# A change to a kernel

A Trainium2 kernel in raw Bass. Each change is traced through the code before it is run; then its result is given, and at the end why.

## The inputs

From the reference program:

~~~python
D_MODEL = 1024
BATCH = 1
SEQ = 512
DEPTH = 2
HEAD_DIM = 64
ROPE_THETA = 10000.0
NORM_EPS = 1e-6
BLOCK = 128
A_HEADS = 6
IDX_HEADS = 8
IDX_DIM = 64
TOPK_MAX = 256
B_GROUPS = ((128, 1), (512, 4), (2048, 16))
B_HEADS_PER_GROUP = 4
B_HEADS = B_HEADS_PER_GROUP * len(B_GROUPS)
C_HEADS = 8
C_KV_HEADS = 2
C_WINDOW = 128
N_BRANCHES = 3
D_FF = 4 * D_MODEL
IN_WIDTHS = (A_HEADS * HEAD_DIM, HEAD_DIM, HEAD_DIM,
             IDX_HEADS * IDX_DIM, IDX_DIM, IDX_HEADS,
             B_HEADS * HEAD_DIM, B_HEADS * HEAD_DIM, B_HEADS * HEAD_DIM,
             C_HEADS * HEAD_DIM, C_KV_HEADS * HEAD_DIM, C_KV_HEADS * HEAD_DIM,
             N_BRANCHES * D_MODEL)
IN_WIDTH = sum(IN_WIDTHS)
SB_HEADS = 4
MLA_HEADS = 4
RWKV_HEADS = 8
SB_WIDTH = SB_HEADS * HEAD_DIM
MLA_WIDTH = MLA_HEADS * HEAD_DIM
RWKV_WIDTH = RWKV_HEADS * HEAD_DIM
MIX_WIDTH = SB_WIDTH + MLA_WIDTH + RWKV_WIDTH
MLA_Q_LORA = 192
MLA_KV_LORA = 128
MLA_NOPE_DIM = 64
MLA_ROPE_DIM = 32
def setup_inputs(seed=0):
    out = dict(first_inputs(seed))
    for name, value in second_inputs(seed + 1).items():
        if name != "x":
            out[name + "_2"] = value
    return out
def setup_inputs(seed=0):
    import zlib
    import numpy as np
    out = dict(_drawn_inputs(seed))
    spreads = {}
    factors = {'idx_k_norm': 3.262,
     'sinks': 8.0,
     'mla_q_norm_2': 8.0,
     'mla_kv_norm_2': 8.0,
     'rwkv_w2_2': 3.809,
     'rwkv_a0_2': 6.695,
     'rwkv_gn_g_2': 8.0,
     'rwkv_gn_b_2': 8.0,
     'ffn_conv_b_2': 8.0}
    for name, (base, spread) in spreads.items():
        noise = np.random.default_rng([zlib.crc32(name.encode()), seed]).standard_normal(out[name].shape)
        drawn = base * np.exp(spread * noise) if base else spread * noise
        out[name] = __import__('jax').numpy.asarray(drawn.astype(out[name].dtype))
    for name, factor in factors.items():
        out[name] = (out[name] * factor).astype(out[name].dtype)
    return out
~~~

## The kernel

This version passes the check below. Parts that the changes do not touch are left out, as marked.

~~~python
from contextlib import ExitStack
import numpy as np
import concourse.bass as bass
from concourse import mybir
F32 = mybir.dt.float32
F32R = mybir.dt.float32r
I32 = mybir.dt.int32
ALU = mybir.AluOpType
ACT = mybir.ActivationFunctionType
AX_X = mybir.AxisListType.X
P = 128
L = 512
D = 1024
DC = D // P
TB = L // P
DEPTH = 2
HD = 64
A_HEADS, IDX_HEADS, B_GROUP_HEADS, C_HEADS = 6, 8, 4, 8
# ... lines 19 to 21 left out
NEG = -1.0e30
TAKEN = -3.0e38
ALPHA = float((2 * DEPTH) ** 0.25)
T_IK, T_AQ, T_AK, T_IQ, T_BQ, T_BK, T_CQ, T_CK = 0, 1, 4, 5, 9, 15, 21, 25
N_QK = 27
# ... lines 27 to 40 left out
P1_ATTN, P1_MLP, P1_IK, P1_SINK, P1_FINAL, P1_NSINK = 0, 8, 16, 17, 25, 40
N_P1 = 33
C1_INV, C1_SIGN, C1_ID, C1_ONE, C1_BLK, C1_CAUSAL, C1_WIN, C1_DIL = 0, 1, 2, 130, 258, 386, 514, 770
C1_DIL16 = C1_DIL + 4 * L
# ... lines 45 to 47 left out
QW = NOPE + RD
# ... lines 49 to 70 left out
    def up(self, instruction, by=1):
        instruction.then_inc(self.sem, by)
        self.n += by
        return self.sem, self.base + self.n
class Banks:
    def __init__(self, start=0, count=8):
        self.fills, self.at, self.next, self.count = [start] * 8, {}, 0, count
    def plan(self, name):
        b = self.next
        self.next = (b + 1) % self.count
        self.fills[b] += 1
        self.at[name] = (b, self.fills[b], 0)
    def plan_body(self, names, times):
        at = []
        before = list(self.fills)
# ... lines 86 to 94 left out
def build(nc, d, debug=False, stop=None):
    ctx = ExitStack()
    with ctx:
# ... lines 98 to 102 left out
        def sb(name, shape, dt=F32):
# ... lines 104 to 109 left out
        cst = place("cst", 4096, 4800)
        prm = place("prm", 8896, 200)
        small = place("small", 9096, 64)
        ctx.enter_context(nc.sbuf_tensor("fence", [P, ROOM], F32))
        ps = ctx.enter_context(nc.psum_tensor("ps", [P, 8, L], F32))
# ... lines 115 to 124 left out
        for turn, names in enumerate((SHARED + EVEN, SHARED + ODD)):
# ... lines 126 to 130 left out
        sems, full, read, landed, S, act_own, dve_own, loaded = sets[0]
# ... lines 132 to 140 left out
        causal = cst[:, C1_CAUSAL:C1_CAUSAL + P]
        u_hi, u_lo = place("u_hi", 9160, DC, L, dt=F32R), place("u_lo", 13256, DC, L, dt=F32R)
        qk = place("qk", 34488, N_QK, L)
# ... lines 144 to 151 left out
        pt = place("pt", 31176, 2, 1536)
        score = place("score", 7176, 3, L)
# ... lines 154 to 167 left out
        def banks_counted(sy):
            for b in range(8):
                sy.sem_inc(read[b], 1)
                sy.sem_inc(full[b], 1)
        def come_ahead(sy):
            for j in range(2):
                sy.sem_inc(landed[j], 16)
        def bank_to_fill(pe, jobs, name, it=None):
            b, n, per = jobs.at[name]
            if per:
                pe.wait_ge(read[b], it * per + (n - 1))
            elif n > 1:
                pe.wait_ge(read[b], n - 1)
            return b
        def bank_filled(eng, jobs, name, it=None):
            b, n, per = jobs.at[name]
            eng.wait_ge(full[b], it * per + n if per else n)
            return b
        def read_of(jobs, name, it=None):
            b, n, per = jobs.at[name]
            return read[b], (it * per + n if per else n)
# ... lines 189 to 219 left out
        def token_inverse(dve, jobs, name, own, roots=1, eps=1e-6):
            b = bank_filled(dve, jobs, name)
            nc.vector.tensor_scalar(token_cols, ps[:, b, 0:2 * TB:2], 1.0 / D, eps, ALU.mult, ALU.add).then_inc(read[b], 1)
            dve.wait_ge(S["root"], roots)
            dve.wait_ge(*own.up(nc.vector.reciprocal(token_cols, token_cols)))
            nc.vector.tensor_copy(flat[:, :, :], token_cols.unsqueeze(2).to_broadcast([P, TB, P])).then_inc(S["spread"], 1)
        def token_turn(pe, last_read=None):
# ... lines 227 to 231 left out
            m.then_inc(S["turned"], 1)
# ... lines 233 to 257 left out
        def norm_apply(dve, gain, r, x, dst=None, lo=False):
# ... lines 259 to 278 left out
        def split_w_hi(act, W, k, count, width=2048):
            raw, hi, lo = W
            nc.scalar.activation(hi[:, k % 2, 0:width], raw[:, k % raw.shape[1], 0:width], ACT.Copy).then_inc(S["w_hi"], 1)
# ... lines 282 to 299 left out
        def dense_tile(pe, jobs, name, W, k, half, first_wait=None, it=None, x=None, first=0):
# ... lines 301 to 304 left out
            for c in range(DC):
                if first_wait is not None:
# ... lines 307 to 317 left out
        def w1_pieces(layer, i):
# ... lines 319 to 321 left out
            if k >= S1_V:
                first = i if i % 2 else i - 1
                to = WA_raw[:, i % 4, :].rearrange("p (k c) -> p k c", c=512)
                rows = slice((i - first) * DC // 2, (i - first + 1) * DC // 2)
# ... lines 326 to 334 left out
        def fetch_next(sy, layer):
            sy.dma_start(prm[:, 0:N_P1], d["prm1"][layer:layer + 1].rearrange("a p c -> p (a c)")).then_inc(S["ahead"], 16)
# ... lines 337 to 351 left out
        def fetch_next2(sy, layer, room):
            sy.wait_ge(S["kept_prm"], 1)
            sy.dma_start(prm[:, 0:N_P2], d["prm2"][layer:layer + 1].rearrange("a p c -> p (a c)")).then_inc(S["ahead"], 16)
# ... lines 355 to 373 left out
        jobs = Banks()
        jobs.plan("sum")
        with nc.Block() as block:
            @block.sync
            def _(sy):
                sy.dma_start(swp[:, 0, :].bitcast(I32), d["pos"]).then_inc(landed[0], 16)
                sy.dma_start(cst[:, 0:C1_ID], d["cst1"][:, 0:C1_ID]).then_inc(landed[0], 16)
                for c in range(DC):
                    sy.dma_start(h[:, c, :], d["x"][c]).then_inc(loaded, 16)
                sy.dma_start(cst[:, C1_ID:C1_CAUSAL], d["cst1"][:, C1_ID:C1_CAUSAL]).then_inc(landed[1], 16)
                fetch_next(sy, 0)
                sy.dma_start(cst[:, C1_CAUSAL:N_C1], d["cst1"][:, C1_CAUSAL:N_C1]).then_inc(landed[2], 16)
# ... lines 386 to 396 left out
            def _(dve, jobs=jobs):
# ... lines 398 to 407 left out
                for dst, quarter in ((sin, 0.0), (cos, 0.25)):
# ... lines 409 to 423 left out
                    nc.vector.tensor_scalar(dst, dst, -3.1415925, None, ALU.max).then_inc(S["rope_arg"], 1)
# ... lines 425 to 428 left out
                nc.vector.tensor_scalar(sin, sin, cst[:, C1_SIGN:C1_SIGN + 1], None, ALU.mult).then_inc(dve_own, 1)
            @block.scalar
            def _(act, jobs=jobs):
                def wave(n, dst):
                    act.wait_ge(S["rope_arg"], n + 1)
                    nc.scalar.activation(dst, dst, ACT.Sin).then_inc(S["rope_sin"], 1)
# ... lines 435 to 443 left out
        for layer in range(DEPTH):
# ... lines 445 to 489 left out
            with nc.Block() as block:
# ... lines 491 to 500 left out
                def _(pe, jobs=jobs):
# ... lines 502 to 513 left out
                    def values(i, s):
                        for kh in range(2):
                            slab_ready(pe, i + kh)
                            w_hi, w_lo = (w.rearrange("p (k c) -> p k c", c=512)[:, :, 0:V_WIDTH[s]]
                                          for w in (WA_hi[:, (i + kh) % 3, :], WA_lo[:, (i + kh) % 4, :]))
                            for tb in range(TB):
                                b = bank_to_fill(pe, jobs, ("v", s, tb)) if kh == 0 else jobs.at["v", s, tb][0]
                                tok = slice(tb, L, TB) if s == 1 else slice(tb * P, (tb + 1) * P)
                                for k in range(DC // 2):
                                    c = kh * DC // 2 + k
                                    m = product3(ps[:, b, 0:V_WIDTH[s]], u_hi[:, c, tok], u_lo[:, c, tok], w_hi[:, k, :], w_lo[:, k, :],
                                                 c == 0, c == DC - 1)
                                if kh == 1:
                                    m.then_inc(full[b], 1)
                                elif (s, tb) == (0, TB - 1):
                                    m.then_inc(S["v_half"], 1)
                                if (s, kh, tb) == (0, 0, 0):
                                    b = bank_to_fill(pe, jobs, "ik_sum")
                                    pe.wait_ge(S["ik_squared"], 1)
                                    nc.tensor.matmul(ps[:, b, :], blk, iksq, start=True, stop=True).then_inc(full[b], 1)
                    def index(b, hp):
                        if b == 1:
                            pe.wait_ge(S["roped"], 1 + TILES.index(T_IQ + hp))
                        for e in range(2):
                            bank = bank_to_fill(pe, jobs, ("index", b, 2 * hp + e))
                            r = slice(HD * e, HD * e + HD)
                            nc.tensor.matmul(ps[:, bank, 0:(b + 1) * P], qk[r, T_IQ + hp, b * P:(b + 1) * P],
                                             qk[r, T_IK, 0:(b + 1) * P], start=True, stop=True).then_inc(full[bank], 1)
# ... lines 542 to 555 left out
                def _(act, jobs=jobs):
                    act.sem_inc(S["w_hi"], AHEAD)
# ... lines 558 to 567 left out
                    def index(b, hp):
                        for e in range(2):
# ... lines 570 to 573 left out
                            nc.scalar.activation(rel[:, e, 0:(b + 1) * P], ps[:, bank, 0:(b + 1) * P], ACT.Relu,
                                                 scale=HD ** -0.5).then_inc(read[bank], 1)
                    for i, k in enumerate(SLABS):
                        if i in VPAIR:
# ... lines 578 to 583 left out
                            for tb in range(TB):
# ... lines 585 to 587 left out
                                else:
# ... lines 589 to 592 left out
                                    nc.scalar.activation(iw[:, tb, :], ps[:, b, at + 3 * HD:at + 3 * HD + IDX_HEADS], ACT.Copy,
                                                         scale=IDX_HEADS ** -0.5).then_inc(read[b], 1)
# ... lines 595 to 617 left out
                def _(dve, jobs=jobs):
# ... lines 619 to 624 left out
                    def rope(i, t, src, done):
                        dve.wait_ge(S["swapped"], 4 * (i + 1))
                        nc.vector.tensor_tensor(qk[:, t, :], src, cos, ALU.mult).then_inc(*done[:2])
                        dve.wait_ge(*own.up(nc.vector.tensor_tensor(halves[:, i % 2, :], halves[:, i % 2, :], sin, ALU.mult)))
                        dve.wait_ge(done[0], done[2])
                        if t in SHARED_TILE:
                            lower, upper = slice(0, HD), slice(HD, P)
                            for to, row, frm in ((SHARED_TILE[t], upper, upper), (SHARED_TILE[t], lower, upper), (t, upper, lower)):
                                dve.wait_ge(*own.up(nc.vector.tensor_tensor(qk[row, to, :], qk[frm, t, :], halves[frm, i % 2, :],
# ... lines 634 to 642 left out
                    def index(b, hp):
                        w = (b + 1) * P
                        for e in range(2):
# ... lines 646 to 654 left out
                            else:
                                dve.wait_ge(S["iscored"], i)
                                nc.vector.scalar_tensor_tensor(score[:, b - 1, 0:w], rel[:, e, 0:w], iw[:, b, hd:hd + 1],
                                                               score[:, b - 1, 0:w], ALU.mult, ALU.add).then_inc(S["iscored"], 1)
                        if hp == IDX_HEADS // 2 - 1:
                            dve.wait_ge(S["iscored"], IDX_HEADS * b)
                            dve.wait_ge(*own.up(nc.vector.tensor_tensor(score[:, b - 1, b * P:w], score[:, b - 1, b * P:w],
                                                                        causal, ALU.add)))
                    def topk():
                        for b in range(1, TB):
                            row = score[:, b - 1, 0:(b + 1) * P]
                            for _ in range(TOPK // 8):
                                yield b
                                dve.wait_ge(*own.up(nc.vector.max(out=small[:, 32:40], in_=row)))
                                dve.wait_ge(*own.up(nc.vector.match_replace(out=row, in_to_replace=small[:, 32:40],
                                                                            in_values=row, imm_value=TAKEN)))
                            dve.wait_ge(*own.up(nc.vector.tensor_scalar(row, row, TAKEN / 2, NEG, ALU.is_gt, ALU.mult)))
# ... lines 672 to 675 left out
                    nc.vector.tensor_scalar(rstd, ps[:, b, :], 1.0 / HD, 1e-6, ALU.mult, ALU.add).then_inc(read[b], 1)
# ... lines 677 to 683 left out
                    for n, t in enumerate(TILES):
                        if n < 2:
                            continue
# ... lines 687 to 689 left out
                        for _ in range(2 + n % 2):
                            if row is not None and n - 1 >= INDEX_AT[row * IDX_HEADS // 2 - 1]:
                                row = next(picks, None)
                    while row is not None:
                        row = next(picks, None)
            close_block()
            b_units = [("B", j, r) for r in range(TB) for j in range(B_GROUP_HEADS // 2)]
            c_units = [("C", j, b) for b in range(TB) for j in range(C_HEADS // 2)]
            a_units = [("A", j, b) for b in range(TB) for j in range(A_HEADS // 2)]
            units = []
            for i, unit in enumerate(b_units):
                units += [unit, *c_units[2 * i:2 * i + 2], *a_units[3 * i // 2:3 * (i + 1) // 2]]
            def unit_width(unit):
                br, hd, b = unit
                return 6 * P if br == "B" else min(b + 1, 2) * P if br == "C" else (b + 1) * P
            def steps():
                for k in range(len(units) + 5):
                    yield [k - lag if 0 <= k - lag < len(units) else None for lag in (0, 1, 3, 4, 5)]
            FIRST = 1024
            BY_DVE = [k for k, unit in enumerate(units) if unit[0] == "B" or k >= len(units) - 2]
            SHARED = [k for k in BY_DVE if units[k][0] == "B"]
            def heads_of_dve(k):
                return 0 if k not in BY_DVE else 1 if k in SHARED else 2
            def heads_of_pool(k):
                return 2 - heads_of_dve(k)
            def turned(k):
# ... lines 716 to 731 stand in the diff
            def half(hd):
                return slice(HD * (hd % 2), HD * (hd % 2) + HD)
            def exps(k):
                return sc[k % 4], unit_width(units[k])
            def per_unit(at, k):
                return small[:, at + 2 * (k % 4):at + 2 * (k % 4) + 2]
            MIN_AT, DEN_AT, INV_AT, SINK_AT, PART_AT = 0, 8, 16, 24, 32
            def turn_done(eng, jobs, k):
                bank, n, _ = jobs.at["pt", k, len(turned(k)) - 1]
                eng.wait_ge(full[bank], n)
            with nc.Block() as block:
                @block.sync
                def _(sy, jobs=jobs):
                    last_b = max(k for k, unit in enumerate(units) if unit[0] == "B")
                    for e in range(2):
                        bank, n, _ = jobs.at["logits", last_b, 1, e]
                        sy.wait_ge(full[bank], n)
                    fetch_ahead(sy, WC[0], d["w1"], S1_MERGE, SLOT)
                @block.tensor
                def _(pe, jobs=jobs):
                    def logits(k):
# ... lines 753 to 758 stand in the diff
                                if br == "A":
                                    nc.tensor.matmul(ps[:, bank, 0:w], qk[r, T_AQ + j, b * P:(b + 1) * P],
                                                     qk[r, T_AK, 0:w], start=True, stop=True).then_inc(full[bank], 1)
                                elif br == "C":
# ... lines 763 to 778 stand in the diff
                        for part, cs in enumerate(turned(k)):
                            last, mine = cs[-1] // n, heads_of_dve(k)
                            if mine:
                                pe.wait_ge(S["scaled_dve"], sum(map(heads_of_dve, range(k))) + min(last + 1, mine))
                            if last >= mine:
                                pe.wait_ge(S["scaled"], sum(map(heads_of_pool, range(k))) + last + 1 - mine)
                            bank = bank_to_fill(pe, jobs, ("pt", k, part))
                            for c in cs:
                                out, src = ps[:, bank, (c % 4) * P:(c % 4 + 1) * P], x[:, c // n, c % n * P:(c % n + 1) * P]
                                m = nc.tensor.transpose(out, src, ident)
                            m.then_inc(full[bank], 1)
                    def values(k):
                        br, j, b = units[k]
                        n = unit_width(units[k]) // P
                        for part in range(len(turned(k))):
                            pe.wait_ge(*read_of(jobs, ("pt", k, part)))
                        bank = bank_to_fill(pe, jobs, ("o", k))
                        for c in range(n):
                            for e in range(2):
                                hd = 2 * j + e
                                if br == "A":
                                    v = av[:, c, :]
                                elif br == "C":
                                    v = cv[:, b + 1 - n + c, hd // 4 * HD:(hd // 4 + 1) * HD]
                                elif c < 4:
                                    v = bv[:, c, hd * HD:(hd + 1) * HD]
                                else:
                                    v = bv[:, b, (4 * (c - 3) + hd) * HD:(4 * (c - 3) + hd + 1) * HD]
# ... lines 807 to 819 stand in the diff
                        b, m, _ = jobs.at["o", k - 2]
                        eng.wait_ge(full[b], m)
                    cs = turned(k)[part]
                    return bank, pt[:, k % 2, cs[0] * P:(cs[-1] + 1) * P], ps[:, bank, 0:len(cs) * P]
                def pt_by_dve(k):
                    return units[k][0] == "B"
                @block.scalar
                def _(act, jobs=jobs):
                    for s0, s1, s2, s3, s4 in steps():
                        if s1 is not None:
                            k = s1
                            x, w = exps(k)
                            act.wait_ge(S["row_min"], k + 1)
                            if units[k][0] == "C":
                                nc.scalar.activation(per_unit(SINK_AT, k), per_unit(SINK_AT, k), ACT.Exp)
                            for e in range(2):
                                nc.scalar.activation(x[:, e, 0:w], x[:, e, 0:w], ACT.Exp, bias=per_unit(MIN_AT, k)[:, e:e + 1],
                                                     scale=-1.0, accum_out=per_unit(DEN_AT, k)[:, e:e + 1]).then_inc(S["exped"], 1)
                        if s4 is not None:
                            k = s4
                            bank = bank_filled(act, jobs, ("o", k))
                            tile, cols = o_place(units[k])
                            nc.scalar.activation(o_hi[:, tile, cols], ps[:, bank, 0:P], ACT.Copy).then_inc(S["o_kept"], 1)
                        if s2 == len(units) - 4:
                            act.wait_ge(S["ahead"], 32)
                            nc.scalar.activation(WC[1][:, 0, 0:FIRST], WC[0][:, 0, 0:FIRST], ACT.Copy).then_inc(S["first_hi"], 1)
                        if s2 is not None and not pt_by_dve(s2):
                            for part in range(len(turned(s2))):
                                bank, dst, src = pt_copy(act, jobs, s2, part)
                                nc.scalar.activation(dst, src, ACT.Copy).then_inc(read[bank], 1)
                @block.gpsimd
                def _(pool, jobs=jobs):
                    for k in range(len(units)):
                        x, w = exps(k)
                        if not heads_of_pool(k):
                            continue
                        pool.wait_ge(S["den_ready"], k + 1)
                        for e in range(heads_of_dve(k), 2):
                            nc.gpsimd.tensor_scalar(x[:, e, 0:w], x[:, e, 0:w], per_unit(INV_AT, k)[:, e:e + 1], None, ALU.mult)\
                              .then_inc(S["scaled"], 1)
                @block.vector
                def _(dve, jobs=jobs):
                    own = Signal(dve_own)
                    dve.wait_ge(*own.up(nc.vector.tensor_scalar(prm[:, P1_NSINK:P1_NSINK + C_HEADS],
                                                                prm[:, P1_SINK:P1_SINK + C_HEADS], -1.0, None, ALU.mult)))
                    for s0, s1, s2, s3, s4 in steps():
                        if s0 is not None:
                            k = s0
                            br, j, b = units[k]
                            x, w = exps(k)
                            if k >= 4:
                                turn_done(dve, jobs, k - 4)
                            mn = per_unit(MIN_AT, k)
                            part0, part1 = (small[:, PART_AT + 4 * (k % 2) + 2 * i:PART_AT + 4 * (k % 2) + 2 * i + 2] for i in range(2))
                            if br == "B":
                                mask = [cst[:, C1_DIL + b * L:C1_DIL + (b + 1) * L], cst[:, C1_DIL16:C1_DIL16 + 256]]
                            elif br == "C":
                                mask = [cst[:, C1_WIN + 256 - w:C1_WIN + 256]]
                            else:
                                mask = [causal if b == 0 else score[:, b - 1, 0:w]]
                            for part, m in enumerate(mask):
                                n = m.shape[1]
                                for e in range(2):
                                    bank = bank_filled(dve, jobs, ("logits", k, part, e))
                                    out = (mn if br == "A" else part1 if part else part0)[:, e:e + 1]
                                    i = nc.vector.tensor_tensor_reduce(out=x[:, e, part * L:part * L + n], in0=ps[:, bank, 0:n], in1=m,
                                                                       scale=-(HD ** -0.5), scalar=-NEG, op0=ALU.add, op1=ALU.min,
                                                                       accum_out=out)
                                    i.then_inc(read[bank], 1)
                            for part in range(len(mask)):
                                for e in range(2):
                                    dve.wait_ge(*read_of(jobs, ("logits", k, part, e)))
                            if br == "B":
                                nc.vector.tensor_tensor(mn, part0, part1, ALU.min).then_inc(S["row_min"], 1)
                            elif br == "C":
                                sink = slice(2 * j, 2 * j + 2)
                                dve.wait_ge(*own.up(nc.vector.tensor_tensor(mn, part0, prm[:, P1_NSINK:P1_NSINK + C_HEADS][:, sink],
                                                                            ALU.min)))
                                nc.vector.tensor_tensor(per_unit(SINK_AT, k), mn, prm[:, P1_SINK:P1_SINK + C_HEADS][:, sink],
                                                        ALU.add).then_inc(S["row_min"], 1)
                            else:
                                dve.sem_inc(S["row_min"], 1)
                        if s4 is not None:
                            k = s4
                            bank = bank_filled(dve, jobs, ("o", k))
                            tile, cols = o_place(units[k])
                            dve.wait_ge(S["o_kept"], k + 1)
                            nc.vector.tensor_tensor(o_lo[:, tile, cols], ps[:, bank, 0:P], o_hi[:, tile, cols].bitcast(F32),
                                                    ALU.subtract).then_inc(read[bank], 1)
                        if s2 is not None and pt_by_dve(s2):
                            for part in range(len(turned(s2))):
                                bank, dst, src = pt_copy(dve, jobs, s2, part)
                                nc.vector.tensor_copy(dst, src).then_inc(read[bank], 1)
                        if s1 is not None:
                            k = s1
                            den = per_unit(DEN_AT, k)
                            dve.wait_ge(S["exped"], 2 * (k + 1))
                            if units[k][0] == "C":
                                dve.wait_ge(*own.up(nc.vector.tensor_tensor(den, den, per_unit(SINK_AT, k), ALU.add)))
                            nc.vector.reciprocal(per_unit(INV_AT, k), den).then_inc(S["den_ready"], 1)
                            if k in BY_DVE:
                                x, w = exps(k)
                                dve.wait_ge(S["den_ready"], k + 1)
                                for e in range(heads_of_dve(k)):
                                    nc.vector.tensor_scalar(x[:, e, 0:w], x[:, e, 0:w], per_unit(INV_AT, k)[:, e:e + 1], None, ALU.mult)\
                                      .then_inc(S["scaled_dve"], 1)
                            if k == len(units) - 1:
                                dve.wait_ge(S["first_hi"], 1)
                                nc.vector.tensor_tensor(WC[2][:, 0, 0:FIRST], WC[0][:, 0, 0:FIRST], WC[1][:, 0, 0:FIRST].bitcast(F32),
                                                        ALU.subtract)
            close_block()
            m_hi, m_lo = place("m_hi", 26568, DC, L, dt=F32R), place("m_lo", 30664, DC, L, dt=F32R)
            gate, gtmp = place("gate", 34760, 3, L), place("gtmp", 36296, 3, L)
            BR = {0: (0, 3), 1: (3, 2), 2: (5, 4)}
            jobs = Banks(start=1)
            jobs.plan_body([(w, q, j) for q in range(2) for w in ("gate", "branch") for j in range(3)], DC // 2)
            for n in range(DC):
                jobs.plan(("wo", n))
            jobs.plan("sum")
# ... lines 939 to 942 left out
            with nc.Block() as block:
# ... lines 944 to 1032 left out
                def _(dve, jobs=jobs):
                    dve.sem_inc(S["gated"], 1)
                    dve.sem_inc(S["m_lo"], 1)
# ... lines 1036 to 1065 left out
                    for n in range(DC):
# ... lines 1067 to 1069 left out
                        dve.sem_inc(S["h_ready"], 1)
# ... lines 1071 to 1090 left out
            with nc.Block() as block:
                @block.sync
                def _(sy, jobs=jobs):
# ... lines 1094 to 1097 left out
                    sy.sem_inc(S["slab_used"], 1)
# ... lines 1099 to 1108 left out
                    else:
                        for c in (slice(0, C1_ID), slice(C2_CAUSAL, C2_SIN)):
                            sy.dma_start(cst[:, c], d["cst2"][:, c]).then_inc(loaded, 16)
                        for to, frm in ((slice(0, 96), slice(0, 96)), (slice(96, P), slice(64, 96))):
                            sy.dma_start(cst[to, C2_SIN:N_C2], d["cst2"][frm, C2_SIN:N_C2]).then_inc(loaded, 16)
# ... lines 1114 to 1126 left out
                            dense_tile(pe, jobs, ("up", t), WF, t // 2, t % 2, it=hf)
# ... lines 1128 to 1174 left out
                def _(act, jobs=jobs):
                    act.sem_inc(S["w_hi"], AHEAD)
# ... lines 1177 to 1204 left out
                def _(pool):
                    pool.sem_inc(S["w_lo"], AHEAD)
# ... lines 1207 to 1213 left out
                    if layer == DEPTH - 1:
# ... lines 1215 to 1220 left out
                        nc.gpsimd.tensor_copy(i4[HD:P, :, 0, :], i4[HD:P, :, 1, :]).then_inc(S["k_ready"], 1)
# ... lines 1222 to 1224 left out
                def _(dve, jobs=jobs):
                    dve.sem_inc(S["hid_sq"], 2)
# ... lines 1227 to 1232 left out
                    for hf in range(2):
                        for t in range(HF):
# ... lines 1235 to 1241 left out
                            dve.sem_inc(S["hid_sq"], 1)
# ... lines 1243 to 1245 left out
                        for n in range(DC):
                            b = bank_filled(dve, jobs, ("down", n), hf)
                            nc.vector.tensor_tensor(h[:, n, :], h[:, n, :], ps[:, b, :], ALU.add).then_inc(read[b], 1)
                            if hf == 1:
                                dve.wait_ge(*read_of(jobs, ("down", n), hf))
                                dve.sem_inc(S["h_ready"], 1)
# ... lines 1252 to 1274 left out
        before = place("before", 15304, PAIRS, L)[:, :, :]
# ... lines 1276 to 1286 left out
        for layer in range(DEPTH):
# ... lines 1288 to 1317 left out
            with nc.Block() as block:
# ... lines 1319 to 1394 left out
                def _(act, jobs=jobs):
# ... lines 1396 to 1402 left out
                    act.sem_inc(S["w_hi"], AHEAD)
                    for c in range(DC):
                        act.wait_ge(S["normed"], c + 1)
                        for dst, done in ((u_hi, "u_hi"), (h, "ln_out")):
                            nc.scalar.activation(dst[:, c, :], h[:, c, :], ACT.Identity,
                                                 bias=small[:, NORM_SHIFT + c:NORM_SHIFT + c + 1]).then_inc(S[done], 1)
                            act.wait_ge(S["u_hi"], c + 1)
                    act.wait_ge(S["prm_ready"], 1)
                    for n, t in enumerate(TILES):
                        b = bank_filled(act, jobs, ("t", t))
                        if t < T2_RW:
                            dst = [sbqk[:, 0, :], sbqk[:, 1, :], sbqk[:, 2, :], sbqk[:, 3, :], cq[:, 0, :], cq[:, 1, :],
                                   ckv][t]
                            nc.scalar.activation(dst, ps[:, b, :], ACT.Copy).then_inc(read[b], 1)
# ... lines 1417 to 1429 left out
                        for at, dst, src in ((T2_CQ, msq[:, 0, :], cq[:, 0, :]), (T2_CQ + 1, msq[0:64, 1, :], cq[0:64, 1, :]),
                                             (T2_CKV, msq[:, 2, :], ckv)):
                            if t == at:
                                act.wait_ge(*read_of(jobs, ("t", t)))
                                nc.scalar.activation(dst, src, ACT.Square).then_inc(S["mla_squared"], 1)
# ... lines 1435 to 1557 left out
            ROW_MIN, ROW_DEN, ROW_INV = 0, 8, 16
# ... lines 1559 to 1574 left out
            with nc.Block() as block:
                @block.tensor
                def _(pe, jobs=jobs):
                    for what, a in STEPS:
# ... lines 1579 to 1601 left out
                        if what == "O":
                            pe.wait_ge(S["sb_weight"], 2 * a + 2)
                            b = bank_to_fill(pe, jobs, ("O", a))
                            for c in range(TB):
                                for e in range(2):
                                    hd = 2 * a + e
                                    i = nc.tensor.matmul(ps[half(hd), b, c * P:L], sbv[:, c, hd * HD:(hd + 1) * HD],
                                                         zs[e][:, zcols(c)], start=(c == 0), stop=(c == TB - 1),
                                                         skip_group_check=True)
# ... lines 1611 to 1660 left out
                def _(act, jobs=jobs):
                    own = Signal(act_own)
                    for what, a in STEPS:
# ... lines 1664 to 1698 left out
                        if what == "E":
                            for e in range(2):
                                act.wait_ge(*read_of(jobs, ("G", a, e)))
                                nc.scalar.activation(logits_of(a, e), logits_of(a, e), ACT.Exp, bias=per_pair(ROW_MIN, a)[:, e:e + 1],
                                                     scale=-1.0, accum_out=per_pair(ROW_DEN, a)[:, e:e + 1]).then_inc(S["exped"], 1)
# ... lines 1704 to 1739 left out
                def _(dve, jobs=jobs):
# ... lines 1741 to 1743 left out
                    for what, a in STEPS:
# ... lines 1745 to 1778 left out
                        if what == "G":
                            w = unit(a)[2]
                            for e in range(2):
# ... lines 1782 to 1785 left out
                                nc.vector.tensor_tensor_reduce(out=logits_of(a, e), in0=ps[:, b, 0:w],
                                                               in1=cst[:, C2_CAUSAL + L - w:C2_CAUSAL + L],
                                                               scale=-(QW ** -0.5), scalar=-NEG, op0=ALU.add, op1=ALU.min,
                                                               accum_out=per_pair(ROW_MIN, a)[:, e:e + 1]).then_inc(read[b], 1)
# ... lines 1790 to 1834 left out
            def mask(c):
# ... lines 1836 to 1849 left out
            AFTER = {"p2": ("ip2", ALU.add), "mt": ("q2", ALU.subtract), "m2": ("im2", ALU.add)}
# ... lines 1851 to 1931 left out
            def front_pe(pe, jobs, g, what):
                b = bank_to_fill(pe, jobs, (what, g))
                src = dict(a=alpha, b=beta, k=rk, r=rr, v=rv)
# ... lines 1935 to 1946 left out
            def front_dve(dve, jobs, g, what):
# ... lines 1948 to 1950 left out
                src = blocks(ps[:, b, :])
# ... lines 1952 to 2078 left out
            with nc.Block() as block:
# ... lines 2080 to 2085 left out
                def _(pe, jobs=jobs):
                    for what in FRONT:
                        front_pe(pe, jobs, 0, what)
                    for g in range(NR + 1):
                        for s in range(len(SOLVE)):
                            if g < NR:
                                for res, lhs, rhs, _ in SOLVE[s]:
# ... lines 2093 to 2095 left out
                                    for j in range(2 * PAIRS):
                                        at = slice(j * CH, (j + 1) * CH)
                                        for r in ROWS:
                                            m = nc.tensor.matmul(ps[r, b, at], T(lhs, g)[r, at], T(rhs, g)[r, at],
                                                                 start=(j == 0), stop=(j == 2 * PAIRS - 1),
                                                                 skip_group_check=True)
# ... lines 2102 to 2111 left out
                def _(act, jobs=jobs):
# ... lines 2113 to 2121 left out
                    for g in range(NR + 1):
                        for s in range(len(SOLVE)):
# ... lines 2124 to 2128 left out
                            if g > 0:
                                what, c = CHAIN[s], 2 * (g - 1) + s // 4
                                if what in "rx":
                                    b = bank_filled(act, jobs, (what, c))
                                    nc.scalar.activation(rbuf if what == "r" else xbuf, ps[:, b, 0:PAIRS * CH], ACT.Copy,
                                                         scale=-1.0 if what == "r" else 1.0).then_inc(read[b], 1)
# ... lines 2135 to 2160 left out
                def _(dve, jobs=jobs):
# ... lines 2162 to 2172 left out
                    for g in range(NR + 1):
                        for s in range(len(SOLVE)):
                            if g < NR:
                                for res, _, _, who in SOLVE[s]:
                                    if who != "act":
                                        b = bank_filled(dve, jobs, (res, g))
                                        dst = inv[g % 2] if res == "inv" else T(res, g)
# ... lines 2180 to 2184 left out
                                for res, *_ in SOLVE[s]:
                                    if res in AFTER:
                                        dst, op = AFTER[res]
# ... lines 2188 to 2322 left out
            with nc.Block() as block:
# ... lines 2324 to 2398 left out
                            dense_tile(pe, jobs, ("up", j), W2, j, 1, it=it)
# ... lines 2400 to 2403 left out
                        dense_tile(pe, jobs, ("up", f"t{j}"), W2, j, 1)
# ... lines 2405 to 2440 left out
                def _(act, jobs=jobs):
                    act.sem_inc(S["gelu"], 1)
                    for k in range(4):
                        act.wait_ge(landed[k], 16)
                        src = W2[0][:, k, :] if k < 2 else WO_raw[:, k, :]
# ... lines 2446 to 2456 left out
                    def pair(conv, up, k, it, j, landings, m=-1):
                        b = bank_filled(act, jobs, conv, it)
                        act.wait_ge(S["gelu"], k + 1)
                        nc.scalar.activation(cv2, ps[:, b, :], ACT.Identity, bias=col(P2_CB, k),
                                             scale=col(P2_CW + 2 * FF2, k)).then_inc(S["mixed"], 1)
# ... lines 2462 to 2525 left out
                def _(dve, jobs=jobs):
                    own = Signal(dve_own)
                    def wo_lo(k):
                        src = W2[0][:, k, :] if k < 2 else WO_raw[:, k, :]
# ... lines 2530 to 2640 left out
    qk = (r("ik", 64) * 2 + r("aq", 384) + r("ak", 64) * 2 + r("iq", 512) + r("bq", 768) + r("bk", 768) + r("cq", 512)
          + r("ck", 64) * 2 + r("ck", 64, 64) * 2)
# ... lines 2643 to 2648 left out
        cut = lambda w, c0: w[:, c0 + n * P:c0 + (n + 1) * P].reshape(-1, P, P).transpose(1, 0, 2).reshape(P, -1)
# ... lines 2650 to 2653 left out
    for half in range(2):
# ... lines 2655 to 2671 left out
    s2 = np.arange(2 * P)[None] - P
# ... lines 2673 to 2735 left out
    prm = np.zeros((DEPTH, P, N_P1), np.float32)
# ... lines 2737 to 2747 left out
    prm = np.zeros((DEPTH, P, N_P2), np.float32)
# ... lines 2749 to 2772 left out
~~~

## The check

Each version is built for the chip and then run in the instruction-level simulator with its race detector on. The run must end, and the outputs must be finite and agree with the reference within bounds. A version can fail by a data race, a semaphore race, a deadlock, NaN or inf, wrong values, a read of memory that it has not written, or a refusal by the build. The simulator fills memory that was never written with NaN and refuses most reads of bytes that still belong to an earlier tile.

## Change 1, to the kernel above

~~~diff
--- before.py
+++ after.py
@@ -716,16 +716,20 @@
                 n = 2 * unit_width(units[k]) // P
                 return [range(at, min(at + 4, n)) for at in range(0, n, 4)]
             jobs = Banks()
-            for s0, s1, s2, s3, s4 in steps():
-                if s0 is not None:
-                    for part in range(2 if units[s0][0] == "B" else 1):
+            def products():
+                for n, (s0, s1, s2, s3, s4) in enumerate(steps()):
+                    kinds = (("logits", s0), ("turn", s2), ("values", s3))
+                    yield from (x for x in (kinds if n % 2 == 0 else kinds[::-1]) if x[1] is not None)
+            for what, k in products():
+                if what == "logits":
+                    for part in range(2 if units[k][0] == "B" else 1):
                         for e in range(2):
-                            jobs.plan(("logits", s0, part, e))
-                if s2 is not None:
-                    for part in range(len(turned(s2))):
-                        jobs.plan(("pt", s2, part))
-                if s3 is not None:
-                    jobs.plan(("o", s3))
+                            jobs.plan(("logits", k, part, e))
+                if what == "turn":
+                    for part in range(len(turned(k))):
+                        jobs.plan(("pt", k, part))
+                if what == "values":
+                    jobs.plan(("o", k))
             def o_place(unit):
                 br, j, b = unit
                 return {"A": 0, "B": 3, "C": 5}[br] + j, (slice(b, L, TB) if br == "B" else slice(b * P, (b + 1) * P))
@@ -753,6 +757,17 @@
                         br, j, b = units[k]
                         w = unit_width(units[k])
                         for part in range(2 if br == "B" else 1):
+                            if part == 1:
+                                banks = [bank_to_fill(pe, jobs, ("logits", k, part, e)) for e in range(2)]
+                                rows = slice(b, L, TB)
+                                for g in (1, 2):
+                                    for e, bank in enumerate(banks):
+                                        m = nc.tensor.matmul(ps[:, bank, (g - 1) * P:g * P], qk[half(e), T_BQ + 2 * g + j, rows],
+                                                             qk[half(e), T_BK + 2 * g + j, rows], start=(g == 1), stop=(g == 2),
+                                                             skip_group_check=True)
+                                        if g == 2:
+                                            m.then_inc(full[bank], 1)
+                                continue
                             for e in range(2):
                                 bank = bank_to_fill(pe, jobs, ("logits", k, part, e))
                                 r = half(e)
@@ -763,16 +778,9 @@
                                     nc.tensor.matmul(ps[:, bank, 0:w], qk[r, T_CQ + j, b * P:(b + 1) * P],
                                                      qk[r, T_CK + j // 2, (b + 1) * P - w:(b + 1) * P],
                                                      start=True, stop=True).then_inc(full[bank], 1)
-                                elif part == 0:
+                                else:
                                     nc.tensor.matmul(ps[:, bank, :], qk[r, T_BQ + j, b:L:TB], qk[r, T_BK + j, :],
                                                      start=True, stop=True).then_inc(full[bank], 1)
-                                else:
-                                    for g in (1, 2):
-                                        rows = slice(b, L, TB)
-                                        m = nc.tensor.matmul(ps[:, bank, (g - 1) * P:g * P], qk[r, T_BQ + 2 * g + j, rows],
-                                                             qk[r, T_BK + 2 * g + j, rows], start=(g == 1), stop=(g == 2),
-                                                             skip_group_check=True)
-                                    m.then_inc(full[bank], 1)
                     def turn(k):
                         x, w = exps(k)
                         n = w // P
@@ -807,13 +815,13 @@
                                 m = nc.tensor.matmul(ps[half(e), bank, 0:P], v, pt[:, k % 2, (e * n + c) * P:(e * n + c + 1) * P],
                                                      start=(c == 0), stop=(c == n - 1), skip_group_check=True)
                         m.then_inc(full[bank], 1)
-                    for s0, s1, s2, s3, s4 in steps():
-                        if s0 is not None:
-                            logits(s0)
-                        if s2 is not None:
-                            turn(s2)
-                        if s3 is not None:
-                            values(s3)
+                    for what, k in products():
+                        if what == "logits":
+                            logits(k)
+                        if what == "turn":
+                            turn(k)
+                        if what == "values":
+                            values(k)
                 def pt_copy(eng, jobs, k, part):
                     bank = bank_filled(eng, jobs, ("pt", k, part))
                     if k >= 2:
~~~

### Trace

1. The hunks in order.
 - Hunk 1 replaces the planning loop with a generator `products()`. Even steps yield logits, turn, values. Odd steps yield `kinds[::-1]`: values, turn, logits. This changes the bank number and fill number of every `logits`, `pt` and `o` job.
 - Hunk 2 makes part 1 of a B unit take both banks first, then run g=1 for e=0,1 and g=2 for e=0,1. It touches two PSUM banks, `T_BQ`/`T_BK` tiles of `qk`, and `full[bank]`.
 - Hunk 3 removes the old part 1 branch and turns `elif part == 0` into `else`.
 - Hunk 4 makes the PE queue follow `products()`.

2. Is the part 1 arithmetic intact? For e=0, g=1 with `start=True` writes columns 0:128 of its bank and clears the bank's bits. Then e=1 does the same in another bank. g=2 with `start=False` writes columns 128:256, whose bits are clear, so it overwrites, as the Trainium skill's PSUM page states. The two banks differ, so neither start clears the other's bits. Each bank receives products of one row half only, `half(e)`, so two row tiles do not share a bank. The increment comes on the g=2 matmul, once per bank. Operand slices are the old ones with `half(e)` for `r`. This closes on `if g == 2: m.then_inc(full[bank], 1)`.

3. Does taking two banks ahead of the matmuls block by itself? `bank_to_fill` waits for `read[b] >= n - 1`, a fill eight places earlier in the plan. A B unit's four logits fills are consecutive and occupy four different banks, so e=1's wait cannot name a fill of the same unit. There is no cycle within the unit.

4. Do plan and PE issue agree? Both iterate `products()`. Within a job, the order is part then e for logits, part for turn, and one for values. Part 1 asks for banks e=0, e=1, as planned. Fill numbers therefore match issue order.

5. Data dependencies of the reversed step m (odd). `values(m-4)` waits for reads of `("pt", m-4, part)`, made by ACT or DVE at their step m-1. Those need `turn(m-4)` from PE step m-1 and, through `pt_copy`, `o` of m-6 from PE step m-2. `turn(m-3)` waits for scaling, which DVE does in its s1 part at step m-2 and Pool after `den_ready`. None needs logits(m). Data dependencies do not close a cycle. The remaining question is the bank ring.

6. When is an `o` bank released? `o(k)` is read first by ACT, then by DVE's subtract with `.then_inc(read[bank], 1)`. Both lie under `s4`, which is step k+5, while PE fills it under s3, step k+4. In the DVE step, `if s0 is not None` precedes `if s4 is not None`. So DVE releases o(m-4) only at step m+1, after `bank_filled(dve, jobs, ("logits", k, part, e))` has passed for every part of logits(m+1). Therefore PE must be able to complete logits(m+1) while that bank is still held: at most seven fills may follow o(m-4) up to the end of logits(m+1).

7. Count under the old order. o(m-4) was the last job of step m, followed by logits(m+1), at most 4 fills. That fits in seven.

8. Count under the new order, m even. o(m-4) is last in step m. Step m+1 then gives o(m-3) 1, turn(m-2), and logits(m+1). A B unit turns 12 blocks in 3 parts; A units turn 2(b+1) blocks, so 1 or 2 parts; C units 1. The worst sum would be 1+3+4 = 8, if units m-2 and m+1 were both B. The unit list has to settle whether that distance of 3 occurs.

9. Unit list from `units += [unit, *c_units[2*i:2*i+2], *a_units[3*i//2:3*(i+1)//2]]`. i=0: B0 C1 C2 A3. i=1: B4 C5 C6 A7 A8. i=2: B9 C10 C11 A12. i=3: B13 C14 C15 A16 A17. i=4: B18 C19 C20 A21. i=5: B22, then C23 C24 A25 A26. i=6: B27, C28, C29, A30. i=7: B31, C32, C33, A34, A35. B distances are 4 or 5, never 3. The even case has at most 1+2+4 = 7 and closes.

10. New order, m odd. After o(m-4), the same step fills turn(m-3) and logits(m), and step m+1 (even) begins with logits(m+1). The sum is parts(m-3) + logits(m) + logits(m+1). First trips: m=5 has o(1), turn of C2 1, logits(5) 2, logits(6) 2, which is 5. m=7: turn(4) 3, logits(7) 2, logits(8) 2, which is 7, just fitting. A sum with 3 for turn and 4 for a B at m+1 needs B units at m-3 and m+1, distance 4, with m odd. Pairs at distance 4 are 0/4 (m=3, no o yet), 9/13 (m=12, even), 18/22 (m=21, odd), 27/31 (m=30, even). So m=21 stands out.

11. Run m=21. `steps()` gives s0=21, s2=18, s3=17; n=21 is odd, so values(17), turn(18), logits(21). Call the bank of `("o", 17)` X.
 - turn(18): w = 768, 12 blocks, 3 parts: banks X+1, X+2, X+3.
 - logits(21), an A unit, one part, two heads: X+4, X+5.
 - Step 22 is even and begins with logits(22), a B unit: part 0 takes X+6 and X+7. Part 1 e=0 takes X+8, which modulo 8 is X.
 So `bank_to_fill(pe, jobs, ("logits", 22, 1, 0))` waits for the read of o(17).

12. Can anyone else supply that read? For an `o` fill ACT's activation increments only `S["o_kept"]`; the sole `read[bank]` increment is DVE's subtract at s4=17, i.e. DVE step 22. DVE at step 22 enters s0=22 first, its `turn_done(18)` passes, it reads part 0, then waits `full` of bank X for part 1 e=0. PE will only raise that after its own wait. PE waits on DVE, DVE waits on PE; both queues are in order. Here the part 1 loop raises no `full` before its two bank waits, but the first of them already blocks, so hunk 2 does not decide it.

13. Do read counts from another fill falsely meet the wait? Bank X's reads number one per fill, and earlier fills account for at most n-2 until o(17) is read. The wait needs n-1. No extra increment is printed inside this block. The omitted `banks_counted` concerns block setup and counts do not shift the ring relation.

14. Other places before step 21. The pt buffer reuse is guarded by `o(k-2)` in `pt_copy`; the `sc` slot by `turn_done(k-4)`, whose turn lies at PE step k-1. Fetching into `WC[0]` waits for both part 1 full increments of the last B unit, the later of which comes after all its products. No earlier fault appears.

15. Weighing. The only fault found is the PE/DVE cycle at unit 22, independent of timing: o(17)'s bank comes round eight fills later, inside the logits that DVE must read before it frees that bank. It is met in the first layer's attention block. The forecast is a deadlock.

Verdict before the run: it deadlocks (chance of passing: 3 in 100).

### Result

The version deadlocked.

~~~text
DeadlockException: Deadlock detected!
simulate(): machine quiescent with 21 timeline(s) still parked — deadlock:
  core 0 I-2056: parked on SemWait { wait: SyncWait { sync_type: semaphore, id: 103, ant_name: Some("bank0_full_0"), wait_mode: sem_ge_imm, wait_value: Some(20), wait_reg: None }, receive_overhead_ns: 0 }
  core 0 I-2481: parked on SemWait { wait: SyncWait { sync_type: semaphore, id: 118, ant_name: Some("bank7_read_0"), wait_mode: sem_ge_imm, wait_value: Some(12), wait_reg: None }, receive_overhead_ns: 12 }
  core 0 I-3052: parked on SemWait { wait: SyncWait { sync_type: semaphore, id: 104, ant_name: Some("bank1_full_0"), wait_mode: sem_ge_imm, wait_value: Some(14), wait_reg: None }, receive_overhead_ns: 4 }
  core 0 I-3258: parked on SemWait { wait: SyncWait { sync_type: semaphore, id: 149, ant_name: Some("den_ready_0"), wait_mode: sem_ge_imm, wait_value: Some(22), wait_reg: None }, receive_overhead_ns: 35 }
[cut]
~~~

## Trying a fix

Trace steps 11 and 12 found it: the tensor queue's `bank7_read_0` at 12 is the unread o(17), wanted by logits(22) part 1. `den_ready_0` at 22 is Pool awaiting unit 21. The Vector queue must release o before reading the new logits.

~~~diff
--- before.py
+++ after.py
@@ -872,4 +872,11 @@
                                                                 prm[:, P1_SINK:P1_SINK + C_HEADS], -1.0, None, ALU.mult)))
                     for s0, s1, s2, s3, s4 in steps():
+                        if s4 is not None:
+                            k = s4
+                            bank = bank_filled(dve, jobs, ("o", k))
+                            tile, cols = o_place(units[k])
+                            dve.wait_ge(S["o_kept"], k + 1)
+                            nc.vector.tensor_tensor(o_lo[:, tile, cols], ps[:, bank, 0:P], o_hi[:, tile, cols].bitcast(F32),
+                                                    ALU.subtract).then_inc(read[bank], 1)
                         if s0 is not None:
                             k = s0
@@ -908,11 +915,4 @@
                             else:
                                 dve.sem_inc(S["row_min"], 1)
-                        if s4 is not None:
-                            k = s4
-                            bank = bank_filled(dve, jobs, ("o", k))
-                            tile, cols = o_place(units[k])
-                            dve.wait_ge(S["o_kept"], k + 1)
-                            nc.vector.tensor_tensor(o_lo[:, tile, cols], ps[:, bank, 0:P], o_hi[:, tile, cols].bitcast(F32),
-                                                    ALU.subtract).then_inc(read[bank], 1)
                         if s2 is not None and pt_by_dve(s2):
                             for part in range(len(turned(s2))):
~~~

At DVE step n, o(n-5) now needs nothing beyond PE step n-1. At most 3 `pt` and 4 logits fills follow it there, seven in all, so its bank cannot return first. ACT reaches `o_kept` with the row minima of step n-1, so no new cycle closes. `pt` reads span at most six later fills. The remaining risk is a left-out placement of `o_lo` or a race hidden after unit 22. Chance of passing: 88 in 100.

The patched version passed the check.

The run confirms that the changed PE order passes once `o` is released first, though it was not run on a chip. The patch cures the fault. It adds an order: DVE's reads of logits(n) now wait behind ACT's `o_kept` for unit n-5. The forecast's seven fills are a bound that is not reached: B units are at least four apart, and no two-part turn shares a step with the logits of a B unit, so at most five follow. No other printed place needs the same mend.

## Why change 1 failed

The deciding rule comes from the code: a bank's next fill waits for its previous read, so the reader must be able to release a bank before it needs that next fill. Before the change, `o` was planned last in its step, and at most four logits fills followed before DVE released it. A chip would hang too, since the waits are unsatisfiable, a cause of hangs that the Trainium skill names; not run.

The trace in hindsight. The forecast was right. Steps 10 to 12 decided it, and they hold. Step 1 is false where it says that hunk 1 changes the bank and fill number of every job: each step plans the same jobs as before, and even steps keep the old order, so their jobs keep their numbers, logits(22) at 101-104 among them. Only odd steps permute theirs, which moves `("o", 17)` from job 100 to job 95. The verdict does not rest on that sentence. Step 10 looked only for a three-part turn followed by a B unit. With B units never closer than four apart (step 9), the other sums above seven need a two-part turn at m-3, and none occurs at odd m where logits(m) or logits(m+1) has four fills, so 21 stays the only case. The patched version keeps hunk 2 whole and passes, which agrees with step 12's claim that hunk 2 does not decide the deadlock. Step 13 mentioned the omitted `banks_counted` calls without resting on them. The run of the patched version showed no second fault.

To carry over. When a change reorders the jobs of a shared bank ring on the producing engine, count the fills from each held bank to the last fill its reader must consume before releasing it. With eight banks, a distance of eight or more is a cycle unless the reader's own order changes too.
